# Ordering of the split first-head score matmuls and their PSUM copies in the PEER routing stage

A Trainium2 kernel in raw Bass, reviewed for correctness before it was run.

## The reference

~~~python
import math
import jax, jax.numpy as jnp
from jax import lax
import numpy as np
D_MODEL = 1024
BATCH = 1
SEQ = 512
DEPTH = 2
N_EVEN = (DEPTH + 1) // 2
N_ODD = DEPTH // 2
S5_WIDTH = D_MODEL // 2
S5_GROUP = 16
S5_GROUPS = S5_WIDTH // S5_GROUP
S5_STATE = 64
S5_DT_MIN = 1e-3
S5_DT_MAX = 1e-1
CONV_WIDTH = D_MODEL // 2
CONV_K = 31
MIX_IN = S5_WIDTH + 2 * CONV_WIDTH
MIX_WIDTH = S5_WIDTH + CONV_WIDTH
HEAD_DIM = 64
N_Q_HEADS = D_MODEL // HEAD_DIM
N_KV_HEADS = 2
Q_PER_KV = N_Q_HEADS // N_KV_HEADS
QKV_WIDTH = (N_Q_HEADS + 2 * N_KV_HEADS) * HEAD_DIM
WINDOW = 128
ROPE_THETA = 500000.0
ROPE_DIM = HEAD_DIM // 4
PEER_HEADS = 8
PEER_N_KEYS = 128
PEER_N_EXPERTS = PEER_N_KEYS * PEER_N_KEYS
PEER_QUERY_DIM = 256
PEER_HALF = PEER_QUERY_DIM // 2
PEER_TOPK = 16
PEER_TOKEN_BLOCK = 128
NORM_EPS = 1e-6
kernel_name = "hybrid_s5_conv_swa_peer"
def rmsnorm(x, g):
    xf = x.astype(jnp.float32)
    y = xf * lax.rsqrt(jnp.mean(xf * xf, axis=-1, keepdims=True) + NORM_EPS) * g.astype(jnp.float32)
    return y.astype(x.dtype)
def s5_mixer(u, lam_re, lam_im, log_step, b_re, b_im, c_re, c_im, d, w_glu):
    bsz, seq, _ = u.shape
    uf = u.astype(jnp.float32).reshape(bsz, seq, S5_GROUPS, S5_GROUP)
    lam = lax.complex(lam_re.astype(jnp.float32), lam_im.astype(jnp.float32))
    dt = jnp.exp(log_step.astype(jnp.float32))[:, None]
    a_bar = jnp.exp(lam * dt)
    b = lax.complex(b_re.astype(jnp.float32), b_im.astype(jnp.float32))
    b_bar = ((a_bar - 1.0) / lam)[..., None] * b
    bu = lax.complex(jnp.einsum('blgh,gph->blgp', uf, jnp.real(b_bar)),
                     jnp.einsum('blgh,gph->blgp', uf, jnp.imag(b_bar)))
    a_seq = jnp.broadcast_to(a_bar, (1, seq) + a_bar.shape)
    def combine(left, right):
        a_l, b_l = left
        a_r, b_r = right
        return a_r * a_l, a_r * b_l + b_r
    _, h = lax.associative_scan(combine, (a_seq, bu), axis=1)
    y = (jnp.einsum('blgp,ghp->blgh', jnp.real(h), c_re.astype(jnp.float32))
         - jnp.einsum('blgp,ghp->blgh', jnp.imag(h), c_im.astype(jnp.float32))
         + d.astype(jnp.float32) * uf)
    y = jax.nn.gelu(y, approximate=False).reshape(bsz, seq, S5_WIDTH)
    out = y * jax.nn.sigmoid(y @ w_glu.astype(jnp.float32))
    return out.astype(u.dtype)
def conv_module(z, dw_w, dw_b, ln_g, ln_b):
    val, gate = jnp.split(z, 2, axis=-1)
    v = val * jax.nn.sigmoid(gate)
    y = lax.conv_general_dilated(v, dw_w[:, None, :], window_strides=(1,),
                                 padding=[(CONV_K - 1, 0)],
                                 dimension_numbers=('NWC', 'WIO', 'NWC'),
                                 feature_group_count=CONV_WIDTH) + dw_b
    yf = y.astype(jnp.float32)
    mu = jnp.mean(yf, axis=-1, keepdims=True)
    var = jnp.mean(jnp.square(yf - mu), axis=-1, keepdims=True)
    yn = (yf - mu) * lax.rsqrt(var + NORM_EPS) * ln_g.astype(jnp.float32) + ln_b.astype(jnp.float32)
    return jax.nn.silu(yn).astype(z.dtype)
def partial_rope(t, pos):
    inv = jnp.power(ROPE_THETA, -jnp.arange(0, ROPE_DIM, 2, dtype=jnp.float32) / ROPE_DIM)
    ang = pos[:, None] * inv[None, :]
    cos = jnp.cos(ang)[None, :, None, :]
    sin = jnp.sin(ang)[None, :, None, :]
    tr = t[..., :ROPE_DIM].astype(jnp.float32)
    x1, x2 = tr[..., :ROPE_DIM // 2], tr[..., ROPE_DIM // 2:]
    rot = jnp.concatenate([x1 * cos - x2 * sin, x2 * cos + x1 * sin], axis=-1).astype(t.dtype)
    return jnp.concatenate([rot, t[..., ROPE_DIM:]], axis=-1)
def sliding_window_attention(h, w_qkv, b_qkv, sinks, w_o):
    bsz, seq, _ = h.shape
    qkv = h @ w_qkv + b_qkv
    q, k, v = jnp.split(qkv, [N_Q_HEADS * HEAD_DIM, (N_Q_HEADS + N_KV_HEADS) * HEAD_DIM], axis=-1)
    pos = jnp.arange(seq, dtype=jnp.float32)
    q = partial_rope(q.reshape(bsz, seq, N_Q_HEADS, HEAD_DIM), pos)
    k = partial_rope(k.reshape(bsz, seq, N_KV_HEADS, HEAD_DIM), pos)
    v = v.reshape(bsz, seq, N_KV_HEADS, HEAD_DIM)
    nb = seq // WINDOW
    q = q.reshape(bsz, nb, WINDOW, N_KV_HEADS, Q_PER_KV, HEAD_DIM)
    k = k.reshape(bsz, nb, WINDOW, N_KV_HEADS, HEAD_DIM)
    v = v.reshape(bsz, nb, WINDOW, N_KV_HEADS, HEAD_DIM)
    def with_prev(t):
        prev = jnp.pad(t[:, :-1], ((0, 0), (1, 0), (0, 0), (0, 0), (0, 0)))
        return jnp.concatenate([prev, t], axis=2)
    kb, vb = with_prev(k), with_prev(v)
    s = jnp.einsum('bnqkgd,bnskd->bnkgqs', q, kb,
                   preferred_element_type=jnp.float32) * (HEAD_DIM ** -0.5)
    qi = jnp.arange(WINDOW)[:, None]
    si = jnp.arange(2 * WINDOW)[None, :]
    diff = WINDOW + qi - si
    band = (diff >= 0) & (diff < WINDOW)
    has_prev = (jnp.arange(nb)[:, None, None] > 0) | (si[None] >= WINDOW)
    valid = band[None] & has_prev
    s = jnp.where(valid[None, :, None, None], s, -jnp.inf)
    sink = sinks.astype(jnp.float32).reshape(N_KV_HEADS, Q_PER_KV)[None, None, :, :, None, None]
    m = jnp.maximum(jnp.max(s, axis=-1, keepdims=True), sink)
    p = jnp.exp(s - m)
    denom = jnp.sum(p, axis=-1, keepdims=True) + jnp.exp(sink - m)
    probs = (p / denom).astype(vb.dtype)
    o = jnp.einsum('bnkgqs,bnskd->bnqkgd', probs, vb)
    o = o.reshape(bsz, seq, N_Q_HEADS * HEAD_DIM).astype(h.dtype)
    return o @ w_o
def peer(h, w_q, sub_keys, u_tab, v_tab):
    bsz, seq, dm = h.shape
    t = bsz * seq
    hf = h.reshape(t, dm)
    q = (hf @ w_q).reshape(t, PEER_HEADS, 2, PEER_HALF)
    scores = jnp.einsum('thcd,hckd->thck', q, sub_keys,
                        preferred_element_type=jnp.float32)
    top_s, top_i = lax.top_k(scores, PEER_TOPK)
    cand_s = top_s[:, :, 0, :, None] + top_s[:, :, 1, None, :]
    cand_i = top_i[:, :, 0, :, None] * PEER_N_KEYS + top_i[:, :, 1, None, :]
    best_s, best_c = lax.top_k(cand_s.reshape(t, PEER_HEADS, PEER_TOPK * PEER_TOPK), PEER_TOPK)
    ids = jnp.take_along_axis(cand_i.reshape(t, PEER_HEADS, PEER_TOPK * PEER_TOPK), best_c, axis=-1)
    gates = jax.nn.softmax(best_s, axis=-1)
    n_exp = PEER_HEADS * PEER_TOPK
    nblk = t // PEER_TOKEN_BLOCK
    def token_block(args):
        xb, ib, gb = args
        u = jnp.take(u_tab, ib, axis=0)
        a = jnp.einsum('cd,ced->ce', xb, u, preferred_element_type=jnp.float32)
        w = (jax.nn.gelu(a, approximate=False) * gb).astype(v_tab.dtype)
        v = jnp.take(v_tab, ib, axis=0)
        return jnp.einsum('ce,ced->cd', w, v).astype(h.dtype)
    out = lax.map(token_block, (hf.reshape(nblk, PEER_TOKEN_BLOCK, dm),
                                ids.reshape(nblk, PEER_TOKEN_BLOCK, n_exp),
                                gates.reshape(nblk, PEER_TOKEN_BLOCK, n_exp)))
    return out.reshape(bsz, seq, dm)
def setup_inputs(seed: int = 0) -> dict:
    key = jax.random.key(seed)
    ks = iter(jax.random.split(key, 40))
    f32 = jnp.float32
    def nrm(shape, scale):
        return jax.random.normal(next(ks), shape, f32) * scale
    x = nrm((BATCH, SEQ, D_MODEL), 1.0)
    norm_mix = 1.0 + nrm((DEPTH, D_MODEL), 0.02)
    norm_ffn = 1.0 + nrm((DEPTH, D_MODEL), 0.02)
    norm_final = 1.0 + nrm((D_MODEL,), 0.02)
    mix_w_in = nrm((N_EVEN, D_MODEL, MIX_IN), D_MODEL ** -0.5)
    s5_lambda_re = -0.5 + nrm((N_EVEN, S5_GROUPS, S5_STATE), 0.01)
    s5_lambda_im = jnp.pi * jnp.arange(S5_STATE, dtype=f32) + nrm((N_EVEN, S5_GROUPS, S5_STATE), 0.01)
    s5_log_step = math.log(S5_DT_MIN) + jax.random.uniform(next(ks), (N_EVEN, S5_GROUPS), f32) * (
        math.log(S5_DT_MAX) - math.log(S5_DT_MIN))
    s5_b_re = nrm((N_EVEN, S5_GROUPS, S5_STATE, S5_GROUP), (2.0 * S5_GROUP) ** -0.5)
    s5_b_im = nrm((N_EVEN, S5_GROUPS, S5_STATE, S5_GROUP), (2.0 * S5_GROUP) ** -0.5)
    s5_c_re = nrm((N_EVEN, S5_GROUPS, S5_GROUP, S5_STATE), 0.5)
    s5_c_im = nrm((N_EVEN, S5_GROUPS, S5_GROUP, S5_STATE), 0.5)
    s5_d = nrm((N_EVEN, S5_GROUPS, S5_GROUP), 1.0)
    s5_w_glu = nrm((N_EVEN, S5_WIDTH, S5_WIDTH), S5_WIDTH ** -0.5)
    conv_dw_w = nrm((N_EVEN, CONV_K, CONV_WIDTH), CONV_K ** -0.5)
    conv_dw_b = nrm((N_EVEN, CONV_WIDTH), 0.01)
    conv_ln_g = 1.0 + nrm((N_EVEN, CONV_WIDTH), 0.02)
    conv_ln_b = nrm((N_EVEN, CONV_WIDTH), 0.01)
    mix_w_out = nrm((N_EVEN, MIX_WIDTH, D_MODEL), MIX_WIDTH ** -0.5)
    attn_w_qkv = nrm((N_ODD, D_MODEL, QKV_WIDTH), D_MODEL ** -0.5)
    attn_b_qkv = nrm((N_ODD, QKV_WIDTH), 0.01)
    attn_sinks = nrm((N_ODD, N_Q_HEADS), 0.5)
    attn_w_o = nrm((N_ODD, N_Q_HEADS * HEAD_DIM, D_MODEL), (N_Q_HEADS * HEAD_DIM) ** -0.5)
    peer_w_q = nrm((DEPTH, D_MODEL, PEER_HEADS * PEER_QUERY_DIM), D_MODEL ** -0.5)
    peer_sub_keys = nrm((DEPTH, PEER_HEADS, 2, PEER_N_KEYS, PEER_HALF), PEER_HALF ** -0.5)
    peer_u = nrm((DEPTH, PEER_N_EXPERTS, D_MODEL), D_MODEL ** -0.5)
    peer_v = nrm((DEPTH, PEER_N_EXPERTS, D_MODEL), 0.3)
    return {
        'x': x, 'norm_mix': norm_mix, 'norm_ffn': norm_ffn, 'norm_final': norm_final,
        'mix_w_in': mix_w_in, 's5_lambda_re': s5_lambda_re, 's5_lambda_im': s5_lambda_im,
        's5_log_step': s5_log_step, 's5_b_re': s5_b_re, 's5_b_im': s5_b_im,
        's5_c_re': s5_c_re, 's5_c_im': s5_c_im, 's5_d': s5_d, 's5_w_glu': s5_w_glu,
        'conv_dw_w': conv_dw_w, 'conv_dw_b': conv_dw_b, 'conv_ln_g': conv_ln_g, 'conv_ln_b': conv_ln_b,
        'mix_w_out': mix_w_out, 'attn_w_qkv': attn_w_qkv, 'attn_b_qkv': attn_b_qkv,
        'attn_sinks': attn_sinks, 'attn_w_o': attn_w_o, 'peer_w_q': peer_w_q,
        'peer_sub_keys': peer_sub_keys, 'peer_u': peer_u, 'peer_v': peer_v,
    }
def reference(x, norm_mix, norm_ffn, norm_final, mix_w_in, s5_lambda_re, s5_lambda_im,
              s5_log_step, s5_b_re, s5_b_im, s5_c_re, s5_c_im, s5_d, s5_w_glu,
              conv_dw_w, conv_dw_b, conv_ln_g, conv_ln_b, mix_w_out, attn_w_qkv, attn_b_qkv,
              attn_sinks, attn_w_o, peer_w_q, peer_sub_keys, peer_u, peer_v):
    for layer in range(DEPTH):
        i = layer // 2
        h = rmsnorm(x, norm_mix[layer])
        if layer % 2 == 0:
            z = h @ mix_w_in[i]
            y_ssm = s5_mixer(z[..., :S5_WIDTH], s5_lambda_re[i], s5_lambda_im[i], s5_log_step[i],
                             s5_b_re[i], s5_b_im[i], s5_c_re[i], s5_c_im[i], s5_d[i], s5_w_glu[i])
            y_conv = conv_module(z[..., S5_WIDTH:], conv_dw_w[i], conv_dw_b[i], conv_ln_g[i], conv_ln_b[i])
            x = x + jnp.concatenate([y_ssm, y_conv], axis=-1) @ mix_w_out[i]
        else:
            x = x + sliding_window_attention(h, attn_w_qkv[i], attn_b_qkv[i], attn_sinks[i], attn_w_o[i])
        x = x + peer(rmsnorm(x, norm_ffn[layer]), peer_w_q[layer], peer_sub_keys[layer],
                     peer_u[layer], peer_v[layer])
    return rmsnorm(x, norm_final)
_drawn_inputs = setup_inputs
def setup_inputs(seed=0):
    import zlib
    import numpy as np
    out = dict(_drawn_inputs(seed))
    spreads = {}
    factors = {'norm_final': 3.007,
     's5_lambda_re': 6.11,
     'conv_ln_b': 3.48,
     'attn_b_qkv': 3.421,
     'attn_sinks': 8.0}
    for name, (base, spread) in spreads.items():
        noise = np.random.default_rng([zlib.crc32(name.encode()), seed]).standard_normal(out[name].shape)
        drawn = base * np.exp(spread * noise) if base else spread * noise
        out[name] = __import__('jax').numpy.asarray(drawn.astype(out[name].dtype))
    for name, factor in factors.items():
        out[name] = (out[name] * factor).astype(out[name].dtype)
    return out
~~~

## The kernel before

This version failed with a data race:

~~~text
PsumBankConflict: PSUM bank conflict (core 0): PE WRITE(p0_psB) and the earlier DVE READ(p0_psB) both use PSUM bank 1, partitions 0-31, and nothing orders them: the earlier instruction is DVE instruction #384 and engine PE is only synchronized with DVE instructions through #383. Two engines may not access one 2048-byte PSUM bank within the same 32-partition quadrant at the same time, reads included and whether or not their bytes overlap (here partitions 0-127 on DVE and 0-127 on PE): the bank is one single-ported RAM per partition and the hardware does not arbitrate. On trn2 the NEFF runs to completion and NRT reports TRAINIUM_NC_ERROR_TYPE_PSUM_COLLISION (NRT_EXEC_COMPLETED_WITH_ERR, code 1004), a colliding read can return corrupted data and a colliding Activation or DVE write is mostly dropped; measured for every pairing of a PE write, an Activation read or write and a DVE read or write in one block, clean across quadrants and across banks. Order the two with a semaphore wait, or put them on different banks. (neuron-cc's scheduler fences such pairs, in a pass concourse does not run; Tile serializes the accesses to each PSUM bank.)
Prior Instruction I-4461 : DVE TensorCopy wait:S[p0_first_score_piece_done]>=1 out=[dt.float32@p0_S_set:[[1024, 128], [1, 128]]] in=[dt.float32@p0_psB_set:[[512, 128], [1, 128]]]  update:S[p0_first_score_piece_taken]++1
[cut]
~~~

Parts that the change does not touch are left out, as marked.

~~~python
import concourse.bass as bass
from concourse import mybir
from concourse.alu_op_type import AluOpType
from contextlib import ExitStack
import math
import numpy as np
P = 128
F32 = mybir.dt.float32
I32 = mybir.dt.int32
U32 = mybir.dt.uint32
F32R = mybir.dt.float32r
ALU = AluOpType
ACT = mybir.ActivationFunctionType
AX_X = mybir.AxisListType.X
SEQ, DM = 512, 1024
NB = SEQ // P
KD = DM // P
EPS = 1e-6
S5_W, S5_G, S5_H, S5_P = 512, 32, 16, 64
NST = S5_G * S5_P // P
UT = S5_W // P
CONV_K = 31
NH, NKV, HD, ROT = 16, 2, 64, 8
QKV = (NH + 2 * NKV) * HD
NEG = -1.0e30
PH, PK, TOPK = 8, 128, 16
NEXP = PK * PK
NQT = 2 * PH
# ... lines 29 to 35 left out
class Sems:
    def __init__(self, nc, ctx, tag):
        self.nc, self.ctx, self.tag, self.made = nc, ctx, tag, []
    def __call__(self, name):
        s = self.nc.alloc_semaphore(self.tag + name)
# ... lines 41 to 94 left out
def hybrid_mixer(nc, D, x, h, hT, low, stat, ident, loaded, iota):
    with ExitStack() as ctx:
        def sb(name, shape, dt=F32):
            return ctx.enter_context(nc.sbuf_tensor(name, shape, dt))
# ... lines 99 to 101 left out
        PAD = CONV_K - 1
# ... lines 103 to 128 left out
        bank = [ctx.enter_context(nc.psum_tensor(f"m0_ps{i}", [P, SEQ], F32)) for i in range(8)]
# ... lines 130 to 164 left out
        N = Norm(sem, "n", x, h, hT, stat, g, tp, ident[:, :])
        tp2 = [bank[i][:, :].rearrange("p (a b) -> p a b", a=4) for i in range(2)]
        N2 = Norm(sem, "n2", x, h, hT, stat, g, tp2, ident[:, :])
        NZ = 12
# ... lines 169 to 287 left out
        def _(dve):
# ... lines 289 to 297 left out
            MAGIC = 12582912.0
# ... lines 299 to 556 left out
def peer(nc, D, layer, x, h, hT, stat, ident, iota, g_next, out=None):
    tag = f"p{layer}_"
    R = 8
    with ExitStack() as ctx:
        def sb(name, shape, dt=F32):
            return ctx.enter_context(nc.sbuf_tensor(tag + name, shape, dt))
# ... lines 563 to 568 left out
        S = sb("S", [P, NB, 2, PK])
# ... lines 570 to 582 left out
        bankA = ctx.enter_context(nc.psum_tensor(tag + "psA", [P, SEQ], F32))
        bankB = ctx.enter_context(nc.psum_tensor(tag + "psB", [P, SEQ], F32))
        hp = ctx.enter_context(nc.psum_tensor(tag + "hp", [P, DM], F32))
        acc = [ctx.enter_context(nc.psum_tensor(f"{tag}acc{p}", [P, DM], F32)) for p in range(2)]
# ... lines 587 to 603 left out
        s_q0, s_qT0 = sem("first_query_piece_done"), sem("first_query_piece_taken")
        s_sd0, s_S0 = sem("first_score_piece_done"), sem("first_score_piece_taken")
        s_xb, s_out = sem("x_block_done"), sem("out_stored")
        N = Norm(sem, "n", x, h, hT, stat, g[:, :], tp, ident[:, :])
        PIECES = (slice(0, P), slice(P, SEQ))
# ... lines 609 to 658 left out
        def _(act):
            def stage_h(v, b):
                held(act, "act", s_ufree, 16 * v + R)
                act.copy(hp[:, :], h[:, b, :]).then_inc(s_h, 1)
            def exponents(v, p):
                held(act, "act", s_best, v + 1)
                act.activation(e[p][:, :], best[p][:, :], ACT.Exp, bias=negm[p][:, 0:1],
                               accum_out=esum[p][:, 0:1]).then_inc(s_exp, 1)
            def take_queries(t, c):
                held(act, "act", s_q, t + 1)
                act.copy(qT[c][:, :], bankA[:, :]).then_inc(s_qT, 1)
            def weights(v, p):
                held(act, "act", s_ufree, 16 * v + 16 + R)
                act.activation(ga[p][:, :], a[p][:, :], ACT.Gelu).then_inc(s_gelu, 1)
                held(act, "act", s_dgfree, v + 1)
                held(act, "act", s_w, v + 1)
                for k in range(TOPK):
                    act.activation(diag[p][:, k, :], ident[:, :], ACT.Copy, scale=w[p][:, k:k + 1]).then_inc(s_dg, 1)
            def step(hd, b, last):
                v, p = 4 * hd + b, b % 2
                if not (last and b == NB - 1):
                    stage_h(v + 1, (b + 1) % NB)
                if not (last and b >= NB - 2):
                    exponents(v + 2, p)
                if b < 2 and not last:
                    take_queries(2 * hd + 2 + b, b)
                if not (last and b == NB - 1):
                    weights(v + 1, 1 - p)
            for n, cols in enumerate(PIECES):
                for c in range(2):
                    act.wait_ge(s_q0, 2 * n + c + 1)
                    act.copy(qT[c][:, cols], acc[0][:, c * SEQ:(c + 1) * SEQ][:, cols]).then_inc(s_qT0, 1)
            stage_h(0, 0)
            exponents(0, 0)
            exponents(1, 1)
            weights(0, 0)
            with act.Fori(0, PH - 1) as hd:
                for b in range(NB):
                    step(hd, b, False)
            for b in range(NB):
                step(PH - 1, b, True)
                N.act_sums(act, b, s_xb, b + 1)
                if b and out is None:
                    N.act_take(act, b - 1)
            if out is None:
                N.act_take(act, NB - 1)
        @block.vector
        def _(dve):
            ch = Chain(dve, s_chain)
            def both(f):
                for c in range(2):
                    f(c).then_inc(s_chain, 1)
                ch.n += 2
                dve.wait_ge(s_chain, ch.n)
            def take_scores(head):
                held(dve, "dve", s_sd, 2 * head + 2)
                for c, bank in enumerate((bankB, bankA)):
                    dve.tensor_copy(S[:, :, c, :], bank[:, :].rearrange("p (b k) -> p b k", b=NB)).then_inc(s_S, 1)
                held(dve, "dve", s_S, 2 * head + 2)
            def route(p, b):
                s = S[:, b, :, :]
                both(lambda c: dve.max(tops[:, c, 0:8], s[:, c, :]))
                both(lambda c: dve.max_index(topi[:, c, 0:8], tops[:, c, 0:8], s[:, c, :]))
                both(lambda c: dve.match_replace(sc2[:, c, :], tops[:, c, 0:8], s[:, c, :], -3.0e38))
                both(lambda c: dve.max(tops[:, c, 8:16], sc2[:, c, :]))
                both(lambda c: dve.max_index(topi[:, c, 8:16], tops[:, c, 8:16], sc2[:, c, :]))
                dve.tensor_copy(topf[:, :, :], topi[:, :, :]).then_inc(s_chain, 1)
                ch.n += 1
                ch.link(dve.tensor_tensor(cand[:, :, :], bc(tops[:, 0, :].unsqueeze(2), [P, TOPK, TOPK]),
                                          bc(tops[:, 1, :].unsqueeze(1), [P, TOPK, TOPK]), ALU.add))
                c1 = cand[:, :, :].rearrange("p a b -> p (a b)")
                c2 = cand2[:, :, :].rearrange("p a b -> p (a b)")
                ch.link(dve.max(best[p][:, 0:8], c1))
                ch.link(dve.max_index(bestc[:, 0:8], best[p][:, 0:8], c1))
                ch.link(dve.match_replace(c2, best[p][:, 0:8], c1, -3.0e38))
                ch.link(dve.max(best[p][:, 8:16], c2))
                ch.link(dve.max_index(bestc[:, 8:16], best[p][:, 8:16], c2))
                ch.link(dve.tensor_scalar(negm[p][:, :], best[p][:, 0:1], -1.0, None, ALU.mult))
                dve.sem_inc(s_best, 1)
                ch.link(dve.tensor_scalar(ab[:, 0, :], bestc[:, :], 4, None, ALU.logical_shift_right))
                ch.link(dve.tensor_scalar(ab[:, 1, :], bestc[:, :], 15, None, ALU.bitwise_and))
                ch.link(dve.tensor_copy(abf[:, :, :], ab[:, :, :]))
                ch.link(dve.tensor_tensor(hit[:, :, :, :], bc(abf[:, :, :].unsqueeze(3), [P, 2, TOPK, TOPK]),
                                          bc(iota[:, :].unsqueeze(1).unsqueeze(1), [P, 2, TOPK, TOPK]), ALU.is_equal))
                ch.link(dve.tensor_tensor(hit[:, :, :, :], hit[:, :, :, :],
                                          bc(topf[:, :, :].unsqueeze(2), [P, 2, TOPK, TOPK]), ALU.mult))
                ch.link(dve.tensor_reduce(sel[:, :, :], hit[:, :, :, :], AX_X, ALU.add))
                ch.link(dve.scalar_tensor_tensor(flat[:, :], sel[:, 0, :], float(PK), sel[:, 1, :], ALU.mult, ALU.add))
                ch.link(dve.tensor_scalar(idu[p][:, :], flat[:, :], float(layer * NEXP), None, ALU.add))
                dve.sem_inc(s_idu, 1)
            def v_indices(p):
                ch.link(dve.tensor_copy(idv[p][:, :], idu[p][:, :]))
                dve.sem_inc(s_idv, 1)
            def dots(v, p):
                held(dve, "dve", s_h, v + 1)
                for k in range(TOPK):
                    dve.wait_ge(s_ug[k % R], 32 * v + 16 * (k // R + 1))
                    dve.tensor_tensor_reduce(urow[:, k % R, :], urow[:, k % R, :], hp[:, :], 1.0, 0.0,
                                             ALU.mult, ALU.add, a[p][:, k:k + 1]).then_inc(s_ufree, 1)
                held(dve, "dve", s_exp, v + 1)
                ch.link(dve.reciprocal(rs[p][:, :], esum[p][:, :]))
                held(dve, "dve", s_gelu, v + 1)
                ch.link(dve.scalar_tensor_tensor(w[p][:, :], ga[p][:, :], rs[p][:, 0:1], e[p][:, :],
                                                 ALU.mult, ALU.mult))
                dve.sem_inc(s_w, 1)
            def step(hd, b, last):
                v, p = 4 * hd + b, b % 2
                dve.sem_clear(s_chain)
                ch.n = 0
                if not (last and b == NB - 1):
                    v_indices(1 - p)
                if b == 2 and not last:
                    take_scores(hd + 1)
                if not (last and b >= NB - 2):
                    route(p, (b + 2) % NB)
                if not (last and b == NB - 1):
                    dots(v + 1, 1 - p)
                held(dve, "dve", s_acc, v + 1)
                ch.link(dve.tensor_tensor(x[:, b, :], x[:, b, :], acc[p][:, :], ALU.add))
                dve.sem_inc(s_accfree, 1)
                if last:
                    dve.sem_inc(s_xb, 1)
                    N.dve_scale(dve, b)
            dve.sem_inc(s_ufree, R)
            dve.sem_inc(s_accfree, 2)
            def take_first(n, blocks):
                for c, bank in enumerate((bankB, bankA)):
                    dve.wait_ge(s_sd0, 2 * n + c + 1)
                    dve.tensor_copy(S[:, blocks, c, :],
                                    bank[:, :].rearrange("p (b k) -> p b k", b=NB)[:, blocks, :]).then_inc(s_S0, 1)
                dve.wait_ge(s_S0, 2 * n + 2)
            take_first(0, slice(0, 1))
            route(0, 0)
            take_first(1, slice(1, NB))
            dve.sem_inc(s_S, 2)
            route(1, 1)
            v_indices(0)
            dots(0, 0)
            with dve.Fori(0, PH - 1) as hd:
                for b in range(NB):
                    step(hd, b, False)
            for b in range(NB):
                step(PH - 1, b, True)
        @block.tensor
        def _(pe):
            def queries(head, c):
                pe.wait_ge(s_wq[c], 16 * (head + 1))
                if c == 1:
                    pe.wait_ge(s_qT, 2 * head + 1)
                else:
                    pe.wait_ge(s_S, 2 * head)
                for k in range(KD):
                    mm = pe.matmul(bankA[:, :], wq[c][:, k, :], hT[:, k, :], start=(k == 0), stop=(k == KD - 1))
                mm.then_inc(s_q, 1)
            def scores(head, c):
                pe.wait_ge(s_keys[c], 16 * (head + 1))
                pe.wait_ge(s_qT, 2 * head + c + 1)
                for b in range(NB):
                    mm = pe.matmul((bankB, bankA)[c][:, b * PK:(b + 1) * PK], qT[c][:, b * P:(b + 1) * P],
                                   keys[c][:, :], start=True, stop=True, skip_group_check=True)
                mm.then_inc(s_sd, 1)
            def release(head, c):
                pe.wait_ge(s_sd, 2 * head + c + 1)
                pe.sem_inc(s_wqfree, 1)
            def step(hd, b, last):
                v, p = 4 * hd + b, b % 2
                if b == 0 and not last:
                    queries(hd + 1, 0)
                if b == 1 and not last:
                    scores(hd + 1, 0)
                    queries(hd + 1, 1)
                pe.wait_ge(s_accfree, v + 1)
                for k in range(TOPK):
                    if k == TOPK // 2 and b == 1 and not last:
                        scores(hd + 1, 1)
                    if k == TOPK // 2 and last and b and out is None:
                        N.pe_turn(pe, b - 1)
                    pe.wait_ge(s_dg, 16 * v + k + 1)
                    pe.wait_ge(s_vg[k % R], 32 * v + 16 * (k // R + 1))
                    for half in range(2):
                        mm = pe.matmul(acc[p][:, half * 512:(half + 1) * 512], diag[p][:, k, :],
                                       vrow[:, k % R, half * 512:(half + 1) * 512],
                                       start=(k == 0), stop=(k == TOPK - 1))
                    mm.then_inc(s_vfree, 1)
                pe.wait_ge(s_vfree, 16 * v + 16 + R)
                pe.sem_inc(s_acc, 1)
                pe.sem_inc(s_dgfree, 1)
                if b == 1 and not last:
                    for c in range(2):
                        release(hd + 1, c)
            for n, cols in enumerate(PIECES):
                for c in range(2):
                    pe.wait_ge(s_wq[c], 16)
                    for k in range(KD):
                        mm = pe.matmul(acc[0][:, c * SEQ:(c + 1) * SEQ][:, cols], wq[c][:, k, :], hT[:, k, cols],
                                       start=(k == 0), stop=(k == KD - 1), skip_group_check=True)
                    mm.then_inc(s_q0, 1)
                for c in range(2):
                    pe.wait_ge(s_keys[c], 16)
                    pe.wait_ge(s_qT0, 2 * n + c + 1)
                    for b in (range(1), range(1, NB))[n]:
                        mm = pe.matmul((bankB, bankA)[c][:, b * PK:(b + 1) * PK], qT[c][:, b * P:(b + 1) * P],
                                       keys[c][:, :], start=True, stop=True, skip_group_check=True)
                    mm.then_inc(s_sd0, 1)
            pe.wait_ge(s_sd0, 4)
            pe.sem_inc(s_q, 2)
            pe.sem_inc(s_qT, 2)
            pe.sem_inc(s_sd, 2)
            pe.sem_inc(s_wqfree, 2)
            pe.sem_inc(s_vfree, R)
            pe.sem_inc(s_dgfree, 2)
            with pe.Fori(0, PH - 1) as hd:
                for b in range(NB):
                    step(hd, b, False)
            for b in range(NB):
                step(PH - 1, b, True)
            if out is None:
                N.pe_turn(pe, NB - 1)
def attention_mixer(nc, D, x, h, hT, stat, ident):
    QUADS = NB * NH // 4
    SLOT = (0, 2, 1, 3)
    with ExitStack() as ctx:
        def sb(name, shape, dt=F32):
            return ctx.enter_context(nc.sbuf_tensor("at_" + name, shape, dt))
        sem = Sems(nc, ctx, "at_")
        g = sb("g", [P, DM])
        wqkv = sb("wqkv", [P, KD, QKV])
        wo = sb("wo", [P, KD, DM])
        bias = sb("bias", [P, QKV])
        cs = sb("cos_sin", [P, 2, NB, ROT])
        sinks = sb("sinks", [P, NH])
        mask = sb("mask", [P, 2, 2 * P])
        qk = sb("qk", [P, NB, NH + NKV, HD])
        kd = sb("kd", [P, NB, NKV, 2, HD])
        v = sb("v", [P, NB + 1, NKV * HD])
        rt = sb("rope_tmp", [P, 4, NH + NKV, ROT])
        qT = sb("qT", [P, NB, KD, P])
        kT = sb("kT", [P, NKV, P + SEQ])
        sc, pe_ = sb("scores", [P, 2, 4, 2 * P]), sb("probs", [P, 2, 4, 2 * P])
        pT = sb("probsT", [P, 2, 8, P])
        sm = sb("softmax_cols", [P, 2, 8, 4])
        bank = [ctx.enter_context(nc.psum_tensor(f"at_ps{i}", [P, 2, 512], F32)) for i in range(4)]
        def B(i):
            return bank[i // 2][:, i % 2, :]
        tp = [B(0).rearrange("p (a b) -> p a b", a=4), B(1).rearrange("p (a b) -> p a b", a=4)]
        s_w = [sem(f"wqkv_rows{i}_loaded") for i in range(KD // 2)]
        s_wo, s_c = sem("wo_loaded"), sem("constants_loaded")
        s_pad = sem("padding_zeroed")
        s_p, s_pt = sem("qkv_piece_done"), sem("qkv_piece_taken")
        s_chain = sem("dve_chain")
        s_rope = sem("block_rotated")
        s_tq, s_tqt = sem("qk_turned"), sem("qk_turned_taken")
        s_s, s_sm, s_nm = sem("scores_done"), sem("scores_masked"), sem("maximum_ready")
        s_e, s_pn = sem("exponents_ready"), sem("probs_ready")
        s_tpd, s_tpt = sem("probs_turned"), sem("probs_turned_taken")
        s_pv, s_pvt = sem("pv_done"), sem("pv_taken")
        s_o, s_xr = sem("out_block_done"), sem("residual_added")
        N = Norm(sem, "n", x, h, hT, stat, g[:, :], tp, ident[:, :])
        PIECES = [(0, 512), (512, 512), (1024, 256)]
        block = sem.block()
        @block.sync
        def _(sp):
            w_d = D["w_qkv"].rearrange("(k p) c -> p k c", p=P)
            for k in range(0, KD, 2):
                sp.dma_start(wqkv[:, k:k + 2, :], w_d[:, k:k + 2, :]).then_inc(s_w[k // 2], 16)
            sp.dma_start(bias[:, :], D["b_qkv"].to_broadcast([P, QKV])).then_inc(s_c, 16)
            sp.dma_start(cs[:, :, :, :], D["rope"]).then_inc(s_c, 16)
            sp.dma_start(sinks[:, :], D["sinks"].to_broadcast([P, NH])).then_inc(s_c, 16)
            sp.dma_start(mask[:, :, :], D["masks"]).then_inc(s_c, 16)
            sp.dma_start(wo[:, :, :], D["w_o"].rearrange("(k p) c -> p k c", p=P)).then_inc(s_wo, 16)
            sp.dma_start(g[:, :], D["g_ffn"][1:2, :].to_broadcast([P, DM])).then_inc(N.g_loaded, 16)
        @block.gpsimd
        def _(pool):
            pool.memset(kT[:, :, 0:P], 0.0).then_inc(s_pad, 1)
            pool.memset(v[:, 0, :], 0.0).then_inc(s_pad, 1)
        @block.scalar
        def _(act):
            for b in range(NB):
                for q in range(2):
                    act.wait_ge(s_tq, 3 * b + q + 1)
                    act.copy(qT[:, b, 4 * q:4 * q + 4, :].rearrange("p a t -> p (a t)"), B(4 + q)).then_inc(s_tqt, 1)
                act.wait_ge(s_tq, 3 * b + 3)
                act.copy(kT[:, :, P + b * P:P + (b + 1) * P],
                         B(6)[:, 0:2 * P].rearrange("p (g t) -> p g t", g=2)).then_inc(s_tqt, 1)
            def exps(n):
                act.wait_ge(s_nm, n + 1)
                if n >= 2:
                    act.wait_ge(s_tpd, n - 1)
                for j in range(4):
                    act.activation(pe_[:, n % 2, j, :], sc[:, n % 2, j, :], ACT.Exp, bias=sm[:, n % 2, 2, j:j + 1],
                                   accum_out=sm[:, n % 2, 5, j:j + 1]).then_inc(s_e, 1)
                act.activation(sm[:, n % 2, 4, :], sm[:, n % 2, 3, :], ACT.Exp).then_inc(s_e, 1)
            exps(0)
            for n in range(QUADS):
                if n + 1 < QUADS:
                    exps(n + 1)
                act.wait_ge(s_tpd, n + 1)
                if n >= 2:
                    act.wait_ge(s_pv, n - 1)
                act.copy(pT[:, n % 2, :, :].rearrange("p (a c) t -> p a (c t)", a=2), bank[2][:, :, :]).then_inc(s_tpt, 1)
                act.wait_ge(s_pv, n + 1)
                b, quad = n // 4, n % 4
                act.copy(hT[:, 2 * quad:2 * quad + 2, b * P:(b + 1) * P],
                         B(6 + n % 2)[:, 0:2 * P].rearrange("p (m t) -> p m t", m=2)).then_inc(s_pvt, 1)
            N.act_all(act, s_xr, [2, 4, 6, 8])
        @block.vector
        def _(dve):
            ch = Chain(dve, s_chain)
            dve.wait_ge(s_c, 64)
            for b in range(NB):
                for q, (c0, cn) in enumerate(PIECES):
                    m = 3 * b + q
                    dve.wait_ge(s_p, m + 1)
                    ps = B(m % 4)
                    if q < 2:
                        dve.tensor_tensor(qk[:, b, 8 * q:8 * q + 8, :].rearrange("p n d -> p (n d)"), ps,
                                          bias[:, c0:c0 + cn], ALU.add).then_inc(s_pt, 1)
                    else:
                        dve.tensor_tensor(qk[:, b, NH:, :].rearrange("p n d -> p (n d)"), ps[:, 0:P],
                                          bias[:, c0:c0 + P], ALU.add).then_inc(s_chain, 1)
                        ch.n += 1
                        dve.tensor_tensor(v[:, b + 1, :], ps[:, P:2 * P], bias[:, c0 + P:c0 + 2 * P],
                                          ALU.add).then_inc(s_pt, 1)
                dve.wait_ge(s_pt, 3 * b + 3)
                dve.wait_ge(s_chain, ch.n)
                x1, x2 = qk[:, b, :, 0:ROT], qk[:, b, :, ROT:2 * ROT]
                co = bc(cs[:, 0, b, :].unsqueeze(1), [P, NH + NKV, ROT])
                si = bc(cs[:, 1, b, :].unsqueeze(1), [P, NH + NKV, ROT])
                for t, (u, w) in enumerate(((x1, co), (x2, si), (x2, co), (x1, si))):
                    dve.tensor_tensor(rt[:, t, :, :], u, w, ALU.mult).then_inc(s_chain, 1)
                ch.n += 4
                dve.wait_ge(s_chain, ch.n)
                dve.tensor_tensor(x1, rt[:, 0, :, :], rt[:, 1, :, :], ALU.subtract).then_inc(s_chain, 1)
                dve.tensor_tensor(x2, rt[:, 2, :, :], rt[:, 3, :, :], ALU.add).then_inc(s_chain, 1)
                ch.n += 2
                dve.wait_ge(s_chain, ch.n)
                dve.tensor_copy(kd[:, b, :, :, :], bc(qk[:, b, NH:, :].unsqueeze(2), [P, NKV, 2, HD])).then_inc(s_rope, 1)
            def front(n):
                b, quad = n // 4, n % 4
                dve.wait_ge(s_s, n + 1)
                if n >= 2:
                    dve.wait_ge(s_e, 5 * (n - 1))
                dve.scalar_tensor_tensor(sc[:, n % 2, :, :], bank[n % 2][:, :, :].rearrange("p a (c k) -> p (a c) k", c=2),
                                         HD ** -0.5, bc(mask[:, min(b, 1), :].unsqueeze(1), [P, 4, 2 * P]),
                                         ALU.mult, ALU.add).then_inc(s_sm, 1)
                dve.wait_ge(s_sm, n + 1)
                c = sm[:, n % 2, :, :]
                sk = sinks[:, 4 * quad:4 * quad + 4]
                ch.link(dve.tensor_reduce(c[:, 0, :], sc[:, n % 2, :, :], AX_X, ALU.max))
                ch.link(dve.tensor_tensor(c[:, 1, :], c[:, 0, :], sk, ALU.max))
                ch.link(dve.tensor_tensor(c[:, 3, :], sk, c[:, 1, :], ALU.subtract))
                dve.tensor_scalar(c[:, 2, :], c[:, 1, :], -1.0, None, ALU.mult).then_inc(s_nm, 1)
            def back(n):
                dve.wait_ge(s_e, 5 * (n + 1))
                c = sm[:, n % 2, :, :]
                ch.link(dve.tensor_tensor(c[:, 6, :], c[:, 5, :], c[:, 4, :], ALU.add))
                ch.link(dve.reciprocal(c[:, 7, :], c[:, 6, :]))
                dve.tensor_tensor(pe_[:, n % 2, :, :], pe_[:, n % 2, :, :],
                                  bc(c[:, 7, :].unsqueeze(2), [P, 4, 2 * P]), ALU.mult).then_inc(s_pn, 1)
            front(0)
            for n in range(QUADS):
                if n + 1 < QUADS:
                    front(n + 1)
                back(n)
            for n in range(2 * NB):
                dve.wait_ge(s_o, n + 1)
                b, half = n // 2, n % 2
                xs = x[:, b, half * 512:(half + 1) * 512]
                dve.tensor_tensor(xs, xs, B(n), ALU.add).then_inc(s_xr, 1)
                if half == 1:
                    N.dve_scale(dve, b)
        @block.tensor
        def _(pe):
            def project(b):
                for q, (c0, cn) in enumerate(PIECES):
                    m = 3 * b + q
                    if m >= 4:
                        pe.wait_ge(s_pt, m - 3)
                    for k in range(KD):
                        if m == 0 and k % 2 == 0:
                            pe.wait_ge(s_w[k // 2], 16)
                        mm = pe.matmul(B(m % 4)[:, 0:cn], hT[:, k, b * P:(b + 1) * P], wqkv[:, k, c0:c0 + cn],
                                       start=(k == 0), stop=(k == KD - 1))
                    mm.then_inc(s_p, 1)
            def turn(b):
                pe.wait_ge(s_rope, b + 1)
                if b:
                    pe.wait_ge(s_tqt, 3 * b)
                for q in range(2):
                    for t in range(4):
                        m = 4 * q + t
                        mm = pe.transpose(B(4 + q)[:, t * P:(t + 1) * P],
                                          qk[:, b, 2 * m:2 * m + 2, :].rearrange("p n d -> p (n d)"), ident[:, :])
                    mm.then_inc(s_tq, 1)
                for t in range(NKV):
                    mm = pe.transpose(B(6)[:, t * P:(t + 1) * P], kd[:, b, t, :, :].rearrange("p n d -> p (n d)"),
                                      ident[:, :])
                mm.then_inc(s_tq, 1)
            project(0)
            for b in range(NB):
                if b + 1 < NB:
# ... lines 1060 to 1114 left out
def build(nc, D, out):
    with ExitStack() as ctx:
        x = ctx.enter_context(nc.sbuf_tensor("x_res", [P, NB, DM], F32))
        ident = ctx.enter_context(nc.sbuf_tensor("ident", [P, P], F32))
        loaded = ctx.enter_context(nc.semaphore("ident_loaded"))
        iota = ctx.enter_context(nc.sbuf_tensor("iota16", [P, TOPK], F32))
        stat = ctx.enter_context(nc.sbuf_tensor("norm_stat", [P, 4, NB], F32))
        h = ctx.enter_context(nc.sbuf_tensor("h", [P, NB, DM], F32))
        with nc.sbuf_tensor("m0_vpad_lo", [P, UT, CONV_K - 1 + SEQ], F32R) as vpad_lo, \
                nc.sbuf_tensor("m0_diag_lo", [P, 8, P], F32R) as diag_lo:
            low = (vpad_lo, diag_lo)
        hT = ctx.enter_context(nc.sbuf_tensor("hT", [P, KD, SEQ], F32))
# ... lines 1127 to 1130 left out
def kernel(**inputs):
# ... lines 1132 to 1161 left out
    D = {"w_qkv": a["attn_w_qkv"][0], "b_qkv": a["attn_b_qkv"], "sinks": a["attn_sinks"].reshape(NH // 4, 2, 2).transpose(0, 2, 1).reshape(1, NH), "w_o": a["attn_w_o"][0],
# ... lines 1163 to 1169 left out
    for name, v in D.items():
        v = np.ascontiguousarray(v)
        arrays[f"in_{name}"] = v
        aps[name] = nc.dram_tensor(f"in_{name}", v.shape, mybir.dt.from_np(v.dtype), kind="ExternalInput").ap()
    out = nc.dram_tensor("out", (SEQ, DM), F32, kind="ExternalOutput").ap()
# ... lines 1175 to 1178 left out
~~~

## The change

The PEER stage splits the first head's queries and scores into token block 0 and then blocks 1 to 3, so that VectorE can begin routing block 0 early. Both pieces of scores go through the same two PSUM banks, `bankB` and `bankA`. The change makes TensorE wait until VectorE has copied the first piece of both banks into `S` before it writes the second piece there. It reuses the existing semaphore `first_score_piece_taken`.

~~~diff
--- before.py
+++ after.py
@@ -855,8 +855,10 @@
                     mm.then_inc(s_q0, 1)
                 for c in range(2):
                     pe.wait_ge(s_keys[c], 16)
                     pe.wait_ge(s_qT0, 2 * n + c + 1)
+                    if n:
+                        pe.wait_ge(s_S0, 2)
                     for b in (range(1), range(1, NB))[n]:
                         mm = pe.matmul((bankB, bankA)[c][:, b * PK:(b + 1) * PK], qT[c][:, b * P:(b + 1) * P],
                                        keys[c][:, :], start=True, stop=True, skip_group_check=True)
                     mm.then_inc(s_sd0, 1)
~~~

## The check

The check is the build for the chip, then a run in the instruction-level simulator with its race detector on. The run must end, and the outputs must be finite and agree with the reference within bounds. The ways it can end:

A. it passes
B. a data race: two accesses to the same memory (SBUF, PSUM or DRAM) that nothing orders, a PSUM bank conflict among them
C. a semaphore race: a wait that different increments can meet, or an increment or clear that is not ordered with a wait and can change what the wait sees
D. deadlock or hang: instructions wait on each other for ever, whether the build finds the cycle, the simulator stops, or the run times out
E. NaN or inf turns up in an output or on the way
F. wrong values: finite, but they differ from the reference by more than the check allows
G. a read of memory that was never written or still holds another tile's data, or an access out of bounds
H. the build refuses the kernel: no space, an operand or instruction that the hardware rules do not allow, or a check of the builder such as low-precision accumulation
I. the chip stops the program with an error

## The review, before the run

**Score banks, first head (highest risk).** TensorE writes `bankB`/`bankA` block 0 at n=0 and blocks 1–3 at n=1. VectorE reads block 0 in `take_first(0, ...)` and the rest in `take_first(1, ...)`. The columns are disjoint, but each tensor is one 2 KiB bank. The skill's PSUM page says two engines collide per bank and quadrant whatever the bytes, so the reuse needs an order.

The new `pe.wait_ge(s_S0, 2)` stands before the n=1 matmuls for both c. `s_S0` rises only through the VectorE copies: `bankB` gives 1 and `bankA` gives 2. A count of 2 therefore means both block 0 reads are over. One shared wait covers c=0 and c=1.

**Can other increments meet that wait?** The third increment comes from `take_first(1)`, which first waits `s_sd0 >= 3`. TensorE raises that only after the n=1, c=0 matmuls, which stand behind the new wait. VectorE's own waits are 2 and 4, and the total is 4. No ambiguity.

**Deadlock.** `take_first(0)` needs `s_sd0` 1 and 2. Both come from n=0, where `if n:` adds no wait. VectorE needs nothing from n=1 to reach `s_S0 = 2`. No cycle.

**Reads of the second piece.** `take_first(1)` reads `bankB` at `s_sd0 >= 3`, while TensorE may write `bankA`, a different bank. It reads `bankA` at 4. The next writer of `bankA` is `queries(1, 0)`, which waits `s_S >= 2`. VectorE gives that with `dve.sem_inc(s_S, 2)` only after `dve.wait_ge(s_S0, 4)`. `scores(1, 0)` into `bankB` follows on the same TensorE stream. Safe.

**`acc[0]` as query scratch.** It spans two banks, one per c. At n=0 ScalarE reads them at `s_q0` 1 and 2. TensorE waits `s_qT0` 1 and 2 for its scores before writing n=1 queries. At n=1 the waits are 3 and 4, so ScalarE has finished with `acc[0]` before `step(0, 0)` writes it. Safe.

**`qT`.** Piece 0 writes columns 0–127 and piece 1 writes columns 128–511. The n=0 scores read only block 0 and the n=1 scores read blocks 1–3. Disjoint and counted.

**Counts entering the loop.** `s_q`, `s_qT`, `s_sd` and `s_S` each begin at 2.
- For head 1, ScalarE waits `s_q >= 3`.
- `scores(1, 0)` and `queries(1, 1)` wait `s_qT >= 3`; `scores(1, 1)` waits 4.
- `take_scores(1)` waits `s_sd >= 4` and ends on `s_S >= 4`; head 2's queries wait `s_S >= 4`.

Each further head adds 2 to all four. ScalarE's first `s_qT` increment follows `s_q >= 3`, which follows TensorE's `pe.sem_inc(s_qT, 2)`, so two sources do not race.

**`S` and the routing temporaries.** `route(0, 0)` reads `S[:, 0]`. The later copy fills `S[:, 1:4]` and is waited for before `route(1, 1)`. `step(0, 0)` and `step(0, 1)` route blocks 2 and 3, and `take_scores` overwrites `S` only at b=2. The chain waits order the temporaries.

**Written bits.** Every score matmul has `start=True, stop=True`. A later start clears bits, not data, and no score group accumulates across matmuls. The n=1 query group starts after the n=0 group in that bank has stopped and been read.

**`wq`/`keys` reload.** `pe.sem_inc(s_wqfree, 2)` stands behind `pe.wait_ge(s_sd0, 4)`, so the head 0 matmuls have retired.

**Numerics and build.** No arithmetic, shape or allocation changes. Three consecutive TensorE waits already occur in `step`.

**Least trust.** The earlier run stopped in layer 0's preamble, so the head loop, the attention block and the second PEER layer were not reached in that run. The visible attention counts hold: project waits `s_pt >= m - 3` for a four-bank ring, and exponents count 5 per quad. The end of attention and the `Norm` helper are not shown. A second, unseen race there is the main remaining chance.

Chances: A 87%, B 6%, C 2%, D 2%, E 0.5%, F 1.5%, G 0.5%, H 0.3%, I 0.2%.

Forecast: A

## The result

The version passed the check.

## Why

The run before the change decides what was wrong. The detector stopped on "PE WRITE(p0_psB) and the earlier DVE READ(p0_psB)". The DVE instruction it names is a TensorCopy of 128 elements per partition that updates `p0_first_score_piece_taken`, which is the `bankB` copy in `take_first(0, slice(0, 1))`. The two pieces use different columns, but `bankB` is `[P, SEQ]` in F32, so it fills exactly one 2 KiB bank and disjoint columns do not help.

In that version TensorE's waits before the n=1 scores were on `s_wq[c]`, `s_keys[c]` and `s_qT0`. The first two repeat, at 16, waits already met at n=0. ScalarE raises `s_qT0` after `s_q0`, which TensorE raises itself. No link of that chain passes through VectorE's copy. `bankA` had the same gap; the report as printed names `bankB`.

**The added wait.** `pe.wait_ge(s_S0, 2)` closes both gaps. In the printed code `s_S0` rises only on the copies in `take_first`, in the order `bankB`, `bankA`, so 2 means both first-piece reads have completed. The increments sit on the copies themselves, so they mark completion. The third increment cannot help meet the wait: it follows `dve.wait_ge(s_sd0, 2 * n + c + 1)` with value 3, and TensorE raises `s_sd0` to 3 only behind the new wait.

**Small slips that would break it** (not run):
- Waiting for 1 would leave the `bankA` read unordered with the c=1 matmuls.
- Dropping `if n:` would deadlock. In code order TensorE would wait for `s_S0` of 2 before its first scores, while VectorE waits for `s_sd0` of 1, which those scores raise.
- Waiting for 4 would deadlock in the same way, because copies 3 and 4 need `s_sd0` of 3 and 4.

**Second-piece reads and the next writer.** VectorE waits for `s_sd0` 3 before `bankB` and 4 before `bankA`. The next write of `bankA` is `queries(1, 0)`, held by `pe.wait_ge(s_S, 2 * head)` with value 2. That value comes from `dve.sem_inc(s_S, 2)`, which follows the wait for `s_S0` of 4 at the end of `take_first(1, ...)`. The standalone increment is therefore safe: the wait before it already covers completion. `scores(1, 0)` into `bankB` comes later on the same TensorE stream.

**`acc[0]` as scratch.** Each half is its own bank. TensorE's waits on `s_qT0` at n=0 reach 1 and 2 before the n=1 queries write those halves again. At n=1 they reach 3 and 4 before `step(0, 0)` accumulates there.

**Values.** The score matmuls each start and stop their own group. The Trainium skill's "PSUM — Partial Sum Buffer" page says a start clears bits over the bank and leaves data it does not write, so starting blocks 1 to 3 does not damage block 0.

The passing run shows that the rest of the kernel, which the failed run did not get through, is also clean under this check. The evidence does not settle what the wait costs in time, nor why each omitted part, such as the `Norm` helper, is safe.

## On a chip

A run on a chip is not shown. By the Trainium skill's "ScalarE: Activation LUTs" page, `Exp` and other table functions are approximations with per-function error budgets. The code feeds layer 0's output into layer 1's top-k routing, where a near tie could select another expert; nothing shown measures that.

## The review in hindsight

The forecast was right. The deciding step was counting `s_S0` by bank: "`bankB` gives 1 and `bankA` gives 2. A count of 2 therefore means both block 0 reads are over." That shows that one wait serves both values of c.

The review then tested two ways the fix could turn into another fault. It asked whether later increments could meet the wait, and found the third held behind `s_sd0 >= 3`. It asked whether the wait could close a cycle, and found that `if n:` leaves VectorE's first two copies free. It also followed each bank to its next writer in the head loop instead of stopping at the reported pair.

Its 6% for a second race was a fair reserve, since the failed run had stopped early and some code was not printed. The run found none.

## What to carry to other kernels

When a stage is split into pieces that reuse a PSUM bank, order every later write after the earlier piece's reads on the other engine, even when the columns are disjoint. The race report above shows that the unit of conflict is the bank and quadrant.

For a wait added as a fix, count which increments reach its value, check that later increments cannot stand in for them, and check that none of the needed ones lies behind the wait itself. Then repeat the check for sibling banks, since a report may name one conflict where there are more.
